# A change to a kernel

A Trainium2 kernel in raw Bass. Each change is traced through the code before it is run; then its result is given, and at the end why.

## The inputs

From the reference program:

~~~python
D_MODEL = 1024
BATCH = 1
SEQ = 512
DEPTH = 2
MIX_WIDTH = D_MODEL
DIFF_HEADS = 4
DIFF_D = D_MODEL // 16
DIFF_DV = 2 * DIFF_D
GLA_HEADS = 4
GLA_DV = D_MODEL // 8
GLA_DK = GLA_DV // 2
GLA_GATE_RANK = 16
GLA_GATE_NORMALIZER = 16.0
GLA_CHUNK = 64
PEER_HEADS = 8
PEER_N_KEYS = 128
PEER_N_EXPERTS = PEER_N_KEYS * PEER_N_KEYS
PEER_D_KEY = 256
PEER_TOPK = 16
PEER_TOKEN_BLOCK = 128
ATTN_Q_BLOCK = 128
RMS_EPS = 1e-6
IN_SIZES = (
    DIFF_HEADS * 2 * DIFF_D,
    DIFF_HEADS * 2 * DIFF_D,
    DIFF_HEADS * DIFF_DV,
    GLA_HEADS * GLA_DK,
    GLA_HEADS * GLA_DK,
    GLA_HEADS * GLA_DV,
    GLA_HEADS * GLA_DV,
    GLA_GATE_RANK,
)
IN_COLS = sum(IN_SIZES)
kernel_name = "hymba_diffattn_gla_peer"
_drawn_inputs = setup_inputs
def setup_inputs(seed: int = 0) -> dict:
    key = jax.random.key(seed)
    ks = jax.random.split(key, 20)
    def nrm(k, shape, scale):
        return jax.random.normal(k, shape, jnp.float32) * scale
    return {
        "x": nrm(ks[0], (BATCH, SEQ, D_MODEL), 1.0),
        "attn_norm_w": 1.0 + nrm(ks[1], (DEPTH, D_MODEL), 0.02),
        "w_in": nrm(ks[2], (DEPTH, D_MODEL, IN_COLS), D_MODEL ** -0.5),
        "diff_q_norm_w": 1.0 + nrm(ks[3], (DEPTH, DIFF_D), 0.02),
        "diff_k_norm_w": 1.0 + nrm(ks[4], (DEPTH, DIFF_D), 0.02),
        "lambda_q1": nrm(ks[5], (DEPTH, DIFF_D), 0.1),
        "lambda_k1": nrm(ks[6], (DEPTH, DIFF_D), 0.1),
        "lambda_q2": nrm(ks[7], (DEPTH, DIFF_D), 0.1),
        "lambda_k2": nrm(ks[8], (DEPTH, DIFF_D), 0.1),
        "diff_out_norm_w": 1.0 + nrm(ks[9], (DEPTH, DIFF_DV), 0.02),
        "gla_gate_w2": nrm(ks[10], (DEPTH, GLA_GATE_RANK, GLA_HEADS * GLA_DK), GLA_GATE_RANK ** -0.5),
        "gla_gate_b": nrm(ks[11], (DEPTH, GLA_HEADS * GLA_DK), 0.01),
        "gla_out_norm_w": 1.0 + nrm(ks[12], (DEPTH, GLA_DV), 0.02),
        "w_out": nrm(ks[13], (DEPTH, MIX_WIDTH, D_MODEL), MIX_WIDTH ** -0.5),
        "ffn_norm_w": 1.0 + nrm(ks[14], (DEPTH, D_MODEL), 0.02),
        "peer_w_q": nrm(ks[15], (DEPTH, D_MODEL, PEER_HEADS * PEER_D_KEY), D_MODEL ** -0.5),
        "peer_sub_keys": nrm(ks[16], (DEPTH, PEER_HEADS, 2, PEER_N_KEYS, PEER_D_KEY // 2),
                             (PEER_D_KEY // 2) ** -0.5),
        "peer_u": nrm(ks[17], (DEPTH, PEER_N_EXPERTS, D_MODEL), D_MODEL ** -0.5),
        "peer_v": nrm(ks[18], (DEPTH, PEER_N_EXPERTS, D_MODEL), PEER_HEADS ** -0.5),
    }
def setup_inputs(seed=0):
    import zlib
    import numpy as np
    out = dict(_drawn_inputs(seed))
    spreads = {}
    factors = {'gla_gate_b': 4.12}
    for name, (base, spread) in spreads.items():
        noise = np.random.default_rng([zlib.crc32(name.encode()), seed]).standard_normal(out[name].shape)
        drawn = base * np.exp(spread * noise) if base else spread * noise
        out[name] = __import__('jax').numpy.asarray(drawn.astype(out[name].dtype))
    for name, factor in factors.items():
        out[name] = (out[name] * factor).astype(out[name].dtype)
    return out
~~~

## The kernel

This version passes the check below. Parts that the changes do not touch are left out, as marked.

~~~python
import math
from contextlib import ExitStack
import concourse.bass as bass
from concourse import mybir
F32 = mybir.dt.float32
U32 = mybir.dt.uint32
ALU = mybir.AluOpType
ACT = mybir.ActivationFunctionType
AX_X = mybir.AxisListType.X
P = 128
EPS = 1e-6
GLA_CHUNK = 64
GATE_NORMALIZER = 16.0
TOPK = 16
HALF = 2
W_COLS = 512
U_RING = 6
V_RING = 6
W_RING = 2
DIAGS = 4
ACT_BANKS = 3
DVE_BANKS = 3
V_EVERY = 8
LEAD = 10
LOWEST = -3.0e38
MASKED = -1.0e30
class Count:
    def __init__(self):
        self.n = {}
    def next(self, name):
        self.n[name] = self.n.get(name, 0) + 1
        return self.n[name]
def trunk(nc, x, attn_norm_w, w_in, q_norm_w, k_norm_w, lq1, lk1, lq2, lk2, diff_norm_w, gate_w2, gate_b,
          gla_norm_w, w_out, ffn_norm_w, w_q, keys_t, peer_u, peer_v, out):
    _, SEQ, D = x.shape
    LAYERS = w_in.shape[0]
    RANK, GK = gate_w2.shape[1:]
    HD = diff_norm_w.shape[1]
    DD = q_norm_w.shape[1]
    QH = D // 2
    HEADS = QH // HD
    GD = GK // HEADS
    PAIRS = HEADS // 2
    KC = D // P
    TILES = SEQ // P
    HALVES = TILES // HALF
    FRONTS = LAYERS * HALVES
    GROUPS = keys_t.shape[2]
    KEYS = keys_t.shape[3]
    PH = GROUPS // 2
    EXPERTS = peer_u.shape[1]
    PROJ_ORDER = (0, 1, 3, 2, 5, 4)
    PROJ = len(PROJ_ORDER)
    GPC = W_COLS // P
    CHUNKS = LAYERS * TILES * PH
    SLOTS = TOPK
    HPC = GPC // 2
    V_DVE = SLOTS // V_EVERY
    V_PE = SLOTS - V_DVE
    HTOK = HALF * P
    SMALL_LOADS = 16 * LAYERS * 11
    u_rows = peer_u.rearrange("l e d -> (l e) d")
    v_rows = peer_v.rearrange("l e d -> (l e) d")
    LAM_INIT = [0.8 - 0.6 * math.exp(-0.3 * l) for l in range(LAYERS)]
    NORM_PARTS = 5
    QK_AT = 2 * 2 * HALF - 1
    QK_FLIP_AT = QK_AT + 8
    LR_AT = QK_AT + 4
    ATTN_AT = QK_FLIP_AT + HALF + 1
    ATTN_STEP = 5
    ATTN_STEPS = HALF * HEADS // 2
    GLA_AT = (LR_AT + 2, LR_AT + 16)
    FINISH_AT = (ATTN_AT + 14, ATTN_AT + 24)
    MIX_AT = (ATTN_AT + 23, FINISH_AT[1] + 5)
    OUT_AT = tuple(p + 2 for p in MIX_AT)
    OUT_STEPS = 2 * D // W_COLS
    STATS_AT = tuple(p + OUT_STEPS for p in OUT_AT)
    MID_STEPS = STATS_AT[1] + 4
    PROJ_STEPS = 2 * PROJ * HALF
    ROUTE_TILE = 5
    ROUTE_STEP = HALF * ROUTE_TILE
    ROUTE_LEAD = 7
    QJ = GROUPS // GPC
    QS = GPC // 2 + HALF
    ROUTE_PARTS = QJ * ROUTE_STEP
    QUERY_AT = STATS_AT[1]
    SIL_AT = (7, 11)
    def product_at(p):
        if p < PROJ_STEPS:
            return ("in", *divmod(p // 2, HALF)) if p % 2 == 0 else None
        for i in range(HALF):
            if p in range(OUT_AT[i], OUT_AT[i] + OUT_STEPS, 2):
                return "out", (p - OUT_AT[i]) // 2, i
        return ("query", 0, 0) if p == QUERY_AT else None
    PRODUCT_PARTS = [2 * (product_at(p) is not None) for p in range(MID_STEPS)]
    PARTS = NORM_PARTS + MID_STEPS + sum(PRODUCT_PARTS) + ROUTE_PARTS
    PARTS_ALONE = PARTS - ROUTE_PARTS + ROUTE_TILE
    tiles = range(HALF)
    groups = [(2 * g, 0, "proj") for g in range(PROJ * HALF)] + [(LR_AT, 1, "lr")]
    groups += [(QK_FLIP_AT + i, 2, "qkT") for i in tiles for _ in range(2)]
    groups += [(ATTN_AT + ATTN_STEP * (s + 1), 3, "aT") for s in range(ATTN_STEPS) for _ in range(2)]
    groups += [(GLA_AT[i] + p, 4 + i, "gla") for i in tiles for p in (4, 4, 7)]
    groups += [(MIX_AT[i], 6, "mixT") for i in tiles for _ in range(2)]
    groups += [(STATS_AT[i] + 2, 7, "h2T") for i in tiles for _ in range(2)]
    groups += [(QUERY_AT, 0, "route"), (QUERY_AT + 2, 1, "route")]
    act_order = ["hT"] * 2 * HALF + [name for _, _, name in sorted(groups)] + ["route"] * (QS * QJ - 2)
    ACT_GROUPS = len(act_order)
    groups = [(OUT_AT[i] + 2 * j, 0, "out") for i in tiles for j in range(OUT_STEPS // 2)]
    groups += [(ATTN_AT + ATTN_STEP * s + h, 3, "attn") for s in range(ATTN_STEPS) for h in (0, 0, 1, 1)]
    groups += [(ATTN_AT + ATTN_STEP * (s + 1) + 2, 3, "attn") for s in range(ATTN_STEPS)]
    groups += [(GLA_AT[i] + p, 4 + i, "gla") for i in tiles for p in (0, 9, 9, 10, 12, 12)]
    dve_order = [name for _, _, name in sorted(groups)]
    DVE_GROUPS = len(dve_order)
    ATTN_DONE = tuple(min(4 * (s + 1), 4 * ATTN_STEPS) + s for s in (HEADS // 2, HEADS))
    def up_to(order, name, n):
        return [at for at, other in enumerate(order) if other == name][n - 1] + 1
    def queried(j):
        return QS * j + GPC // 2 if j else 3
    def scored(j, i):
        return QS * j + GPC // 2 + i + 1 if j else 2 * (i + 1)
    def read(k, name, n):
        return k * DVE_GROUPS + up_to(dve_order, name, n)
    def emptied(k, name, n):
        return k * ACT_GROUPS + up_to(act_order, name, n)
    with ExitStack() as ctx:
        def sb(name, shape, dt=F32):
            return ctx.enter_context(nc.sbuf_tensor(name, shape, dt))
        def sem(name):
            return ctx.enter_context(nc.semaphore(name))
        u_ring = sb("u_ring", [P, U_RING, D])
        v_ring = sb("v_ring", [P, V_RING, D])
        w_ring = sb("w_ring", [P, W_RING, KC, W_COLS])
        xs = sb("xs", [P, TILES, D])
        h2 = sb("h2", [P, TILES, D])
        hT = sb("hT", [P, KC, HTOK])
        mix = sb("mix", [P, HALF, D])
        h1 = mix
# ... lines 138 to 142 left out
        qT = sb("qT", [P, HEADS, HTOK])
        v_nat = sb("v_nat", [P, TILES, QH])
        hT_flat = hT[:, :, :].rearrange("p c t -> p (c t)")
        aT = hT_flat.rearrange("p (h c) -> p h c", h=HEADS)
# ... lines 147 to 152 left out
        lrT = sb("lrT", [RANK + 1, HTOK])
        lam_in = h2[:, TILES - 1, 0:4 * LAYERS * DD].rearrange("p (a l d) -> p a l d", a=4, l=LAYERS)
        lam_sum = sb("lam_sum", [P, 2, LAYERS])
        neg_lam = sb("neg_lam", [P, LAYERS])
# ... lines 157 to 167 left out
        def gla_scratch(t0):
            flat = h2[:, t0:t0 + HALF, :].rearrange("p i d -> p (i d)")
            qd, ki, kdc, sil, qkiT = (flat[:, a:b] for a, b in (
                (0, GK), (GK, 2 * GK), (2 * GK, 4 * GK), (4 * GK, 4 * GK + QH), (4 * GK + QH, 2 * D)))
            return (qd, ki, kdc.rearrange("p (c k) -> p c k", c=2), sil,
                    qkiT.rearrange("p (a t) -> p a t", a=4))
# ... lines 174 to 179 left out
        ms = sb("ms", [P, 2 * 2 * HEADS * HALF])
        rs = sb("rs", [P, 2 * 2 * HEADS * HALF])
        neg_max = sb("neg_max", [P, 4])
        row_sum = sb("row_sum", [P, 4])
        row_inv = sb("row_inv", [P, 4])
        qpT = work[:, 0:2 * GPC * HTOK].rearrange("p (b g c) -> p b g c", b=2, g=GPC)
        scores = mix[:, :, :].rearrange("p i (b g k) -> p i b g k", b=2, k=KEYS)
        free = [2 * GPC * HTOK]
        def scratch(n, dt=F32):
            free[0] += n
            ap = work[:, free[0] - n:free[0]]
            return ap if dt == F32 else ap.bitcast(dt)
        PICKS = HPC * TOPK
        top_s = scratch(GPC * TOPK).rearrange("p (g k) -> p g k", k=TOPK)
        top_i = scratch(GPC * TOPK, U32).rearrange("p (g k) -> p g k", k=TOPK)
        top_f = scratch(GPC * TOPK).rearrange("p (g k) -> p g k", k=TOPK)
        cand = scratch(PICKS * TOPK).rearrange("p (h k) -> p h k", h=HPC)
        best = scratch(PICKS).rearrange("p (h k) -> p h k", h=HPC)
        expo = scratch(PICKS).rearrange("p (h k) -> p h k", h=HPC)
        pos = scratch(PICKS, U32)
        pos_ij = scratch(2 * PICKS, U32).rearrange("p (a k) -> p a k", a=2)
        pos_f = scratch(2 * PICKS).rearrange("p (a k) -> p a k", a=2)
        sel = scratch(2 * PICKS).rearrange("p (a k) -> p a k", a=2)
        pick = scratch(PICKS * TOPK)
        gsum = sb("gsum", [P, HPC])
        gates = sb("gates", [P, TILES, PH, TOPK])
        experts = sb("experts", [P, TILES, PH * TOPK], U32)
        dots = sb("dots", [P, 2, SLOTS])
        acts = sb("acts", [P, 2, SLOTS])
        wts = sb("wts", [P, 2, SLOTS])
        diag = sb("diag", [P, DIAGS, P])
        peer_acc = ctx.enter_context(nc.psum_tensor("peer_acc", [P, D], F32))
        act_bank = [ctx.enter_context(nc.psum_tensor(f"act_bank{i}", [P, 512], F32)) for i in range(ACT_BANKS)]
        dve_bank = [ctx.enter_context(nc.psum_tensor(f"dve_bank{i}", [P, 512], F32)) for i in range(DVE_BANKS)]
        x_loaded = [sem(f"x_loaded{t}") for t in range(TILES)]
        small_loaded = sem("small_loaded")
        attn_w_loaded = sem("attn_w_loaded")
        ffn_w_loaded = sem("ffn_w_loaded")
        keys_loaded = sem("keys_loaded")
        w_loaded = [sem(f"w_loaded{i}") for i in range(W_RING)]
        u_landed = [sem(f"u_landed{i}") for i in range(U_RING)]
        v_landed = [sem(f"v_landed{i}") for i in range(V_RING)]
        stored = sem("stored")
        consts_ready = sem("consts_ready")
        pool_step = sem("pool_step")
        act_step = sem("act_step")
        dve_step = sem("dve_step")
        prep_ready = sem("prep_ready")
        lam_exp = sem("lam_exp")
        act_filled = sem("act_filled")
        act_emptied = sem("act_emptied")
        dve_filled = sem("dve_filled")
        dve_emptied = sem("dve_emptied")
        sums_ready = sem("sums_ready")
        seed_ready = sem("seed_ready")
        squares_ready = sem("squares_ready")
        h1_ready = sem("h1_ready")
        h2_ready = sem("h2_ready")
        qk_ready = sem("qk_ready")
        scores_ready = sem("scores_ready")
        exp_ready = sem("exp_ready")
        a_ready = sem("a_ready")
        soft_ready = sem("soft_ready")
        g_ready = sem("g_ready")
        gla_ready = sem("gla_ready")
# ... lines 245 to 255 left out
        peer_added = sem("peer_added")
        block = ctx.enter_context(nc.Block())
        def by_vector(s):
            return s % V_EVERY == V_EVERY - 1
        def v_count(c, s):
            mine = s // V_EVERY + 1
            return c * V_DVE + mine if by_vector(s) else c * V_PE + s + 1 - s // V_EVERY
        def interleave(front, slot_u, slot_v, begin):
            parts = (None for k in range(FRONTS) for _ in front(k))
            for _ in range(PARTS_ALONE):
                next(parts)
            for s in range(SLOTS):
                slot_u(0, s)
            done = 0
            for n in range(CHUNKS * SLOTS):
                c, s = divmod(n, SLOTS)
                if c + 1 < CHUNKS:
                    slot_u(c + 1, s)
                if s == 0:
                    begin(c)
                due = min(n + 1, LEAD) + (n + 1) * PARTS // (HALF * PH * SLOTS)
                for _ in range(due - done):
                    next(parts, None)
# ... lines 279 to 281 left out
        def _(sp):
            def load_x(t0):
                for t in range(t0, t0 + HALF):
                    sp.dma_start(xs[:, t, :], x[0, t * P:(t + 1) * P, :]).then_inc(x_loaded[t], 16)
# ... lines 286 to 288 left out
            def load_w(n, source):
                if n >= W_RING:
                    sp.wait_ge(*used[n - W_RING])
                sp.dma_start(w_ring[:, n % W_RING], source).then_inc(w_loaded[n % W_RING], 16)
            n = 0
            for k in range(FRONTS):
# ... lines 295 to 302 left out
                used += [(dve_filled, read(k, "out", D // W_COLS + j + 1)) for j in range(D // W_COLS)]
                used += [(act_filled, emptied(k, "route", queried(j))) for j in range(QJ)]
                for j, source in enumerate(sources):
                    load_w(n, source)
                    n += 1
                    if k % HALVES == HALVES - 1 and l + 1 < LAYERS and j == 2:
                        sp.wait_ge(h1_ready, HALF * (k + 1))
                        sp.dma_start(norm_w[:, 0, :], attn_norm_w[l + 1].partition_broadcast(P)).then_inc(attn_w_loaded, 16)
                    if k % HALVES == 0 and l > 0 and j == 2:
                        sp.wait_ge(h2_ready, HALF * k)
                        sp.dma_start(norm_w[:, 1, :], ffn_norm_w[l].partition_broadcast(P)).then_inc(ffn_w_loaded, 16)
                        sp.wait_ge(act_filled, ACT_GROUPS * k)
                        sp.dma_start(keysT[:], keys_t[l]).then_inc(keys_loaded, 16)
                    if k == 0 and j == 1:
                        small = 0
                        for ll in range(LAYERS):
# ... lines 319 to 334 left out
                        sp.dma_start(keysT[:], keys_t[0]).then_inc(keys_loaded, 16)
                        for t0 in range(HALF, TILES, HALF):
                            load_x(t0)
            for t in range(TILES):
                sp.wait_ge(peer_added, (LAYERS - 1) * TILES + t + 1)
                sp.dma_start(out[0, t * P:(t + 1) * P, :], xs[:, t, :]).then_inc(stored, 16)
            sp.wait_ge(stored, 16 * TILES)
        @block.gpsimd
        def _(pool):
            count = Count()
            def link(ins):
                ins.then_inc(pool_step, 1)
                pool.wait_ge(pool_step, count.next("step"))
            def keep(ap, op, base, mult, pattern, fill):
                link(pool.affine_select(out=ap, in_=ap, compare_op=op, fill=fill, base=base,
                                        pattern=pattern, channel_multiplier=mult))
# ... lines 351 to 373 left out
            def gather(table, ring, depth, landed, c, s):
                n = c * SLOTS + s
                tile, head = divmod(c, PH)
                e = head * TOPK + s
                pool.indirect_dma_start(
                    ring[:, n % depth, :], None, table,
                    bass.IndirectOffsetOnAxis(ap=experts[:, tile % TILES, e:e + 1], axis=0),
                ).then_inc(landed[n % depth], 16)
            for c in range(-1, CHUNKS):
                if c + 1 < CHUNKS and (c + 1) % HPC == 0:
                    k, part = divmod(c + 1, HALF * PH)
                    i, head = divmod(part, PH)
                    pool.wait_ge(routed, (k * QJ + head // HPC) * HALF + i + 1)
                for s in range(SLOTS):
                    if c + 1 < CHUNKS:
                        n = (c + 1) * SLOTS + s
                        if n >= U_RING:
                            pool.wait_ge(u_used, n - U_RING + 1)
                        gather(u_rows, u_ring, U_RING, u_landed, c + 1, s)
                    if c >= 0:
                        n = c * SLOTS + s
                        if n >= V_RING:
                            old_c, old_s = divmod(n - V_RING, SLOTS)
                            pool.wait_ge(v_added if by_vector(old_s) else v_used, v_count(old_c, old_s))
                        gather(v_rows, v_ring, V_RING, v_landed, c, s)
        @block.scalar
        def _(act):
            count = Count()
            def link(ins):
                ins.then_inc(act_step, 1)
                act.wait_ge(act_step, count.next("step"))
            def bank():
                n = count.next("bank")
                act.wait_ge(act_filled, n)
                return act_bank[(n - 1) % ACT_BANKS]
            def empty(to, cols=512, rows=P):
                b = bank()
                nc.scalar.activation(to, b[0:rows, 0:cols], ACT.Copy).then_inc(act_emptied, 1)
            def rsqrt_seed(cols, width):
                link(nc.scalar.activation(seed_ln[:, cols], sq[:, cols], ACT.Ln, bias=eps_c[:], scale=1.0 / width))
                nc.scalar.activation(seed[:, cols], seed_ln[:, cols], ACT.Exp, scale=-0.5).then_inc(seed_ready, 1)
            def stats(t, i):
                link(nc.scalar.activation(square[:], xs[:, t, :], ACT.Square, accum_out=sq[:, i:i + 1]))
                rsqrt_seed(slice(i, i + 1), D)
            def empty_hT(i):
                for g in range(2):
                    empty(hT[:, 4 * g:4 * g + 4, i * P:(i + 1) * P])
            act.wait_ge(consts_ready, 1)
            def front(k):
                l, t0 = k // HALVES, (k % HALVES) * HALF
                for p in range(NORM_PARTS):
                    if p < HALF:
                        if l == 0:
                            act.wait_ge(x_loaded[t0 + p], 16)
                        else:
                            act.wait_ge(peer_added, (l - 1) * TILES + t0 + p + 1)
                        stats(t0 + p, p)
                    if p >= 3:
                        empty_hT(p - 3)
                    yield
                for p in range(MID_STEPS):
                    j, i = divmod(p // 2, HALF)
                    if p == 1 and k:
                        act.wait_ge(routed, k * QJ * HALF)
                    if p % 2 == 1 and j < PROJ:
                        source = PROJ_ORDER[j]
                        if source < 2:
                            empty(dqk[:, i, source * QH:(source + 1) * QH])
                        elif source == 2:
                            empty(v_nat[:, t0 + i, :])
                        else:
                            empty(gla_in[:, i, (source - 3) * W_COLS:(source - 2) * W_COLS])
                    if p == QUERY_AT + 1:
                        empty(qpT[:, 0, :, 0:P])
                    for _ in range(PRODUCT_PARTS[p]):
                        yield
                    if p == QUERY_AT + 3:
                        empty(scores[:, 0, 0])
                    if p == LR_AT + 1:
                        empty(lrT[0:RANK, :], HTOK, RANK)
                    i = p - QK_FLIP_AT - 1
                    if 0 <= i < HALF:
                        empty(qT[:, :, i * P:(i + 1) * P])
                        empty(kT[:, :, (t0 + i) * P:(t0 + i + 1) * P])
                    if p in (QK_AT + 1, QK_AT + 3):
                        i = (p - QK_AT) // 2
                        if i:
                            act.wait_ge(sums_ready, count.next("sums"))
                        act.wait_ge(act_emptied, emptied(k, "proj", 2 * HALF))
                        nc.scalar.activation(square[:], dqk[:, i, :], ACT.Square).then_inc(squares_ready, 1)
                    if p == QK_AT + 5:
                        act.wait_ge(sums_ready, count.next("sums"))
                        rsqrt_seed(slice(0, HALF * 4 * HEADS), DD)
                    if p == QK_AT + 6 and k == 0:
                        act.wait_ge(prep_ready, 1)
                        nc.scalar.activation(lam_sum[:], lam_sum[:], ACT.Exp).then_inc(lam_exp, 1)
                    attend(t0, p - ATTN_AT)
                    for i in range(HALF):
                        linear(k, t0, i, p - GLA_AT[i])
                    for i in range(HALF):
                        finish(k, i, p - FINISH_AT[i])
                        if p == MIX_AT[i] + 1:
                            empty_hT(i)
                        if p == STATS_AT[i]:
                            act.wait_ge(dve_emptied, read(k, "out", D // W_COLS * (i + 1)))
                            stats(t0 + i, i)
                        if p == STATS_AT[i] + 3:
                            empty_hT(i)
                    yield
                for p in range(ROUTE_PARTS):
                    if p == 2:
                        empty(qpT[:, 0, :, P:2 * P])
                    if p == 4:
                        empty(scores[:, 1, 0])
                    j, part = divmod(p + ROUTE_LEAD, ROUTE_STEP)
                    if 0 < j < QJ and part in (2, 4):
                        empty(qpT[:, j % 2, part - 2:part, :])
                    if 0 < j < QJ and part == 6:
                        if j >= 2:
                            act.wait_ge(routed, (k * QJ + j - 1) * HALF)
                        for i in range(HALF):
                            empty(scores[:, i, j % 2])
                    n, part = divmod(p, ROUTE_TILE)
                    if part == 3:
                        act.wait_ge(gate_arg, k * QJ * HALF + n + 1)
                        nc.scalar.activation(expo, expo, ACT.Exp).then_inc(gate_exp, 1)
                    yield
            def attend(t0, at):
                step, part = divmod(at, ATTN_STEP)
                if part == 1 and 0 < step <= ATTN_STEPS:
                    i, hg = divmod(step - 1, HEADS // 2)
                    keys = (t0 + i + 1) * P
                    for h in (2 * hg, 2 * hg + 1):
                        empty(aT[:, h, 0:keys], keys)
                if part == 3 and 0 <= step < ATTN_STEPS:
                    keys = (t0 + step // (HEADS // 2) + 1) * P
                    act.wait_ge(scores_ready, count.next("scores"))
# ... lines 511 to 537 left out
            def finish(k, i, part):
                if part == 0:
                    act.wait_ge(dve_emptied, max(read(k, "gla", 6 * (i + 1)),
                                                 read(k, "attn", ATTN_DONE[i])))
                    nc.scalar.activation(square[:], mix[:, i, :], ACT.Square).then_inc(squares_ready, 1)
                if part == 2:
                    act.wait_ge(sums_ready, count.next("sums"))
                    rsqrt_seed(slice(0, 2 * HEADS), HD)
            def begin(c):
                act.wait_ge(u_used, (c + 1) * SLOTS)
                nc.scalar.activation(acts[:, c % 2, :], dots[:, c % 2, :], ACT.Gelu).then_inc(act_ready, 1)
            def slot_v(c, s):
                if s == 0:
                    act.wait_ge(wts_ready, c + 1)
                if by_vector(s):
                    return
                n = v_count(c, s) - 1
                if n >= DIAGS:
                    act.wait_ge(v_used, n - DIAGS + 1)
                nc.scalar.activation(diag[:, n % DIAGS, :], ident[:], ACT.Copy,
                                     scale=wts[:, c % 2, s:s + 1]).then_inc(diag_ready, 1)
            interleave(front, lambda c, s: None, slot_v, begin)
        @block.vector
        def _(dve):
            count = Count()
            def link(ins):
                ins.then_inc(dve_step, 1)
                dve.wait_ge(dve_step, count.next("step"))
            def tell(ins, sem, name):
                ins.then_inc(sem, 1)
                dve.wait_ge(sem, count.next(name))
            def bank():
                n = count.next("bank")
                dve.wait_ge(dve_filled, n)
                return dve_bank[(n - 1) % DVE_BANKS]
            def release(ins):
                tell(ins, dve_emptied, "emptied")
            def rsqrt(cols, width):
                dve.wait_ge(seed_ready, count.next("seed"))
                nc.vector.tensor_scalar(ms[:, cols], sq[:, cols], 1.0 / width, EPS, ALU.mult, ALU.add)
                link(nc.vector.tensor_tensor(rs[:, cols], seed[:, cols], seed[:, cols], ALU.mult))
                link(nc.vector.tensor_tensor(rs[:, cols], rs[:, cols], ms[:, cols], ALU.mult))
                link(nc.vector.tensor_scalar(rs[:, cols], rs[:, cols], -0.5, 1.5, ALU.mult, ALU.add))
                link(nc.vector.tensor_tensor(rs[:, cols], rs[:, cols], seed[:, cols], ALU.mult))
            def norm(to, t, i, weight, ready, name):
                rsqrt(slice(i, i + 1), D)
                tell(nc.vector.scalar_tensor_tensor(out=to, in0=xs[:, t, :], scalar=rs[:, i:i + 1], in1=weight,
                                                    op0=ALU.mult, op1=ALU.mult), ready, name)
            def over(ap, n, w):
                return ap.unsqueeze(2).to_broadcast([P, n, w])
            def each(ap, n, w):
                return ap.unsqueeze(1).to_broadcast([P, n, w])
            def prepare():
                dve.wait_ge(small_loaded, SMALL_LOADS)
                for a in range(2):
                    link(nc.vector.tensor_tensor(lam_in[:, 2 * a], lam_in[:, 2 * a], lam_in[:, 2 * a + 1], ALU.mult))
                    ins = nc.vector.tensor_reduce(lam_sum[:, a, :], lam_in[:, 2 * a], op=ALU.add, axis=AX_X)
                    if a == 0:
                        link(ins)
                ins.then_inc(prep_ready, 1)
                for l in range(LAYERS):
                    link(nc.vector.tensor_scalar_mul(qk_w[:, l, 0, :], qk_w[:, l, 0, :], DD ** -0.5))
                    link(nc.vector.tensor_scalar_mul(head_w[:, l, 0, :], head_w[:, l, 0, :], 1.0 - LAM_INIT[l]))
            dve.wait_ge(consts_ready, 1)
            def first8(values, tops, index, n):
                for g in range(n):
                    ins = nc.vector.max(tops[:, g, 0:8], values[:, g, :])
                link(ins)
                for g in range(n):
                    nc.vector.max_index(index[:, g, 0:8], tops[:, g, 0:8], values[:, g, :])
                for g in range(n):
                    ins = nc.vector.match_replace(values[:, g, :], tops[:, g, 0:8], values[:, g, :], LOWEST)
                link(ins)
            def next8(values, tops, index, n):
                for g in range(n):
                    ins = nc.vector.max(tops[:, g, 8:16], values[:, g, :])
                link(ins)
                for g in range(n):
                    ins = nc.vector.max_index(index[:, g, 8:16], tops[:, g, 8:16], values[:, g, :])
                link(ins)
            def front(k):
# ... lines 619 to 621 left out
                for p in range(NORM_PARTS):
                    if 1 <= p <= HALF:
                        norm(h1[:, p - 1, :], t0 + p - 1, p - 1, norm_w[:, 0, :], h1_ready, "h1")
                    yield
                if k % HALVES == 0 and l > 0:
                    link(nc.vector.memset(state[:, 0], 0.0))
                if k == 0:
                    prepare()
                for p in range(MID_STEPS):
                    for i in range(HALF):
                        j, odd = divmod(p - OUT_AT[i] - 1, 2)
                        if 0 <= j < D // W_COLS and not odd:
                            b = bank()
                            v = xs[:, t0 + i, j * W_COLS:(j + 1) * W_COLS]
# ... lines 636 to 646 left out
                    if p in (QK_AT + 7, QK_AT + 8):
# ... lines 648 to 650 left out
                        for j in range(2):
# ... lines 652 to 655 left out
                            else:
                                tell(ins, qk_ready, "qk")
                    if p == QK_AT + 9 and k == 0:
                        dve.wait_ge(lam_exp, 1)
                        link(nc.vector.tensor_tensor(neg_lam[:], lam_sum[:, 1, :], lam_sum[:, 0, :], ALU.subtract))
                        for ll in range(LAYERS):
                            link(nc.vector.tensor_scalar_add(neg_lam[:, ll:ll + 1], neg_lam[:, ll:ll + 1],
                                                             -LAM_INIT[ll]))
                    attend(k, l, t0, p - ATTN_AT)
                    for i in range(HALF):
                        linear(k, t0, i, p - GLA_AT[i])
                    for i in range(HALF):
                        finish(l, t0, i, p - FINISH_AT[i])
                        if p == STATS_AT[i] + 1:
                            dve.wait_ge(ffn_w_loaded, 16 * (l + 1))
                            norm(h2[:, t0 + i, :], t0 + i, i, norm_w[:, 1, :], h2_ready, "h2")
                    yield
                for p in range(ROUTE_PARTS):
                    n, part = divmod(p, ROUTE_TILE)
                    j, i = divmod(n, HALF)
                    route(k, l, t0, i, j, part)
                    yield
            def attend(k, l, t0, at):
                step, part = divmod(at, ATTN_STEP)
                keys = (t0 + step // (HEADS // 2) + 1) * P
                now = 0 <= step < ATTN_STEPS
                if at == 1:
                    dve.wait_ge(act_emptied, emptied(k, "qkT", 2 * HALF))
                if part in (1, 2) and now:
                    for m in (2 * part - 2, 2 * part - 1):
                        b = bank()
                        release(nc.vector.tensor_tensor(probs[:, m, 0:keys], b[:, 0:keys],
                                                        causal[:, SEQ - keys:], ALU.add))
                    if part == 2:
                        tell(nc.vector.tensor_reduce(neg_max[:], probs[:, :, 0:keys], op=ALU.max, axis=AX_X,
                                                     negate=True), scores_ready, "scores")
                if part == 3 and 0 < step <= ATTN_STEPS:
                    i, hg = divmod(step - 1, HEADS // 2)
                    b = bank()
                    release(nc.vector.tensor_copy(mix[:, i, hg * 2 * HD:(hg + 1) * 2 * HD], b[:, 0:2 * HD]))
                if part == 4 and now:
                    dve.wait_ge(exp_ready, count.next("exp"))
                    link(nc.vector.reciprocal(row_inv[:], row_sum[:]))
# ... lines 699 to 760 left out
            def finish(l, t0, i, part):
# ... lines 762 to 770 left out
                if part == 4:
# ... lines 772 to 774 left out
                    tell(nc.vector.tensor_tensor(mix[:, i, QH:D], mix[:, i, QH:D], sil, ALU.mult), mix_ready, "mix")
            def route(k, l, t0, i, j, part):
                t, heads = t0 + i, slice(j * HPC, (j + 1) * HPC)
                square_of = [P, HPC, TOPK, TOPK]
# ... lines 779 to 782 left out
                def looked_up(c):
                    link(nc.vector.tensor_tensor(flat, over(pos_f[:, c, :], PICKS, TOPK),
                                                 each(iota[:], PICKS, TOPK), ALU.is_equal))
                    link(nc.vector.tensor_tensor(four, four, fs[:, :, c, :].unsqueeze(2).to_broadcast(square_of),
                                                 ALU.mult))
                    link(nc.vector.tensor_reduce(sel[:, c, :], flat, op=ALU.add, axis=AX_X))
                if part == 0:
                    dve.wait_ge(act_emptied, emptied(k, "route", scored(j, i)))
                    first8(scores[:, i, j % 2], top_s, top_i, GPC)
                if part == 1:
# ... lines 793 to 799 left out
                    first8(cand, best, best_pos, HPC)
                    next8(cand, best, best_pos, HPC)
                    tell(nc.vector.tensor_tensor(expo, best, over(best[:, :, 0], HPC, TOPK), ALU.subtract),
                         gate_arg, "gate_arg")
                if part == 3:
                    nc.vector.tensor_scalar(pos_ij[:, 0, :], pos, 4, None, ALU.logical_shift_right)
                    link(nc.vector.tensor_scalar(pos_ij[:, 1, :], pos, TOPK - 1, None, ALU.bitwise_and))
                    link(nc.vector.tensor_copy(pos_f, pos_ij))
                    looked_up(0)
                if part == 4:
                    looked_up(1)
                    dve.wait_ge(gate_exp, (k * QJ + j) * HALF + i + 1)
                    link(nc.vector.tensor_reduce(gsum[:], expo, op=ALU.add, axis=AX_X))
                    link(nc.vector.reciprocal(gsum[:], gsum[:]))
                    link(nc.vector.tensor_tensor(gates[:, t, heads], expo, over(gsum[:], HPC, TOPK), ALU.mult))
                    link(nc.vector.scalar_tensor_tensor(out=sel[:, 0, :], in0=sel[:, 0, :], scalar=float(KEYS),
                                                        in1=sel[:, 1, :], op0=ALU.mult, op1=ALU.add))
                    tell(nc.vector.tensor_scalar_add(experts[:, t, j * PICKS:(j + 1) * PICKS], sel[:, 0, :],
                                                     float(l * EXPERTS)), routed, "routed")
            def add_tile(tile):
                dve.wait_ge(v_used, (tile + 1) * PH * V_PE)
                v = xs[:, tile % TILES, :]
                tell(nc.vector.tensor_tensor(v, v, peer_acc[:], ALU.add), peer_added, "peer_added")
            def begin(c):
                if c % PH == 0 and c > 0:
                    add_tile(c // PH - 1)
                tile, head = divmod(c, PH)
                dve.wait_ge(act_ready, c + 1)
                tell(nc.vector.tensor_tensor(wts[:, c % 2, :], acts[:, c % 2, :], gates[:, tile % TILES, head, :],
                                             ALU.mult), wts_ready, "wts")
            def slot_u(c, s):
                tile, n = c // PH, c * SLOTS + s
                dve.wait_ge(u_landed[n % U_RING], 16 * (n // U_RING + 1))
                row = u_ring[:, n % U_RING, :]
                tell(nc.vector.scalar_tensor_tensor(
                    out=row, in0=row, scalar=1.0, in1=h2[:, tile % TILES, :],
                    op0=ALU.mult, op1=ALU.mult, accum_out=dots[:, c % 2, s:s + 1]), u_used, "u_used")
            def slot_v(c, s):
                if not by_vector(s):
                    return
                tile, n = c // PH, c * SLOTS + s
                dve.wait_ge(v_landed[n % V_RING], 16 * (n // V_RING + 1))
                v = xs[:, tile % TILES, :]
                tell(nc.vector.scalar_tensor_tensor(out=v, in0=v_ring[:, n % V_RING, :],
                                                    scalar=wts[:, c % 2, s:s + 1], in1=v,
                                                    op0=ALU.mult, op1=ALU.add), v_added, "v_added")
            interleave(front, slot_u, slot_v, begin)
            add_tile(LAYERS * TILES - 1)
        @block.tensor
        def _(pe):
            count = Count()
            weights = [0]
            def fill_act():
                n = count.next("act")
                if n > ACT_BANKS:
                    pe.wait_ge(act_emptied, n - ACT_BANKS)
                return act_bank[(n - 1) % ACT_BANKS]
            def fill_dve():
                n = count.next("dve")
                if n > DVE_BANKS:
                    pe.wait_ge(dve_emptied, n - DVE_BANKS)
                return dve_bank[(n - 1) % DVE_BANKS]
            def all_emptied():
                pe.wait_ge(act_emptied, count.n["act"])
            def flip(blocks):
                b = fill_act()
                for j, block_ in enumerate(blocks):
                    ins = nc.tensor.transpose(b[:, j * P:(j + 1) * P], block_, ident[:])
                ins.then_inc(act_filled, 1)
            def next_weights():
                n = weights[0]
                weights[0] += 1
                pe.wait_ge(w_loaded[n % W_RING], 16 * (n // W_RING + 1))
                return w_ring[:, n % W_RING]
            def flip_tile(source):
                for g in range(2):
                    flip([source[:, (4 * g + j) * P:(4 * g + j + 1) * P] for j in range(4)])
            def product(b, i, w, half):
                for c in range(half * KC // 2, (half + 1) * KC // 2):
                    ins = nc.tensor.matmul(b[:], hT[:, c, i * P:(i + 1) * P], w[:, c, :],
                                           start=(c == 0), stop=(c == KC - 1))
                return ins
            pe.wait_ge(consts_ready, 1)
            def front(k):
# ... lines 884 to 891 left out
                for p in range(MID_STEPS):
                    if product_at(p):
                        kind, j, i = product_at(p)
                        if kind == "query":
                            pe.wait_ge(act_emptied, emptied(k, "h2T", 2))
                            w = next_weights()
                            b = fill_act()
                            query(b, w, 0, 0)
                            yield
                            query(b, w, 0, 1).then_inc(act_filled, 1)
                            yield
                        else:
                            if kind == "in":
                                if i == 0:
                                    w = next_weights()
                                b, filled = fill_act(), act_filled
                            else:
                                if i == 0:
                                    w_of_out.append(next_weights())
                                w = w_of_out[j]
                                if j == 0:
                                    pe.wait_ge(act_emptied, emptied(k, "mixT", 2 * (i + 1)))
                                b, filled = fill_dve(), dve_filled
                            product(b, i, w, 0)
                            yield
                            product(b, i, w, 1).then_inc(filled, 1)
                            yield
                    if p == LR_AT:
                        pe.wait_ge(small_loaded, SMALL_LOADS)
                        b_lr = fill_act()
                        for c in range(KC):
                            ins = nc.tensor.matmul(b_lr[0:RANK, 0:HTOK], w_lr[:, l, c, :], hT[:, c, :],
                                                   start=(c == 0), stop=(c == KC - 1))
                        ins.then_inc(act_filled, 1)
                    i = p - QK_FLIP_AT
                    if 0 <= i < HALF:
                        pe.wait_ge(qk_ready, k * HALF + i + 1)
                        for j in range(2):
                            flip([dqk[:, i, j * QH + h * P:j * QH + (h + 1) * P] for h in range(HEADS)])
                    attend(k, t0, p - ATTN_AT)
                    for i in range(HALF):
                        linear(k, l, t0, i, p - GLA_AT[i])
                    for i in range(HALF):
                        if p == MIX_AT[i]:
                            pe.wait_ge(mix_ready, k * HALF + i + 1)
                            flip_tile(mix[:, i, :])
                        if p == QUERY_AT + 2 and i == 0:
                            pe.wait_ge(keys_loaded, 16 * (l + 1))
                            pe.wait_ge(act_emptied, emptied(k, "route", 1))
                            score(0, 0)
                        if p == STATS_AT[i] + 2:
                            pe.wait_ge(h2_ready, k * HALF + i + 1)
                            flip_tile(h2[:, t0 + i, :])
                    yield
                for p in range(ROUTE_PARTS):
                    if p == 0:
                        pe.wait_ge(act_emptied, emptied(k, "h2T", 2 * HALF))
                        b = fill_act()
                        query(b, w, 1, 0)
                    if p == 1:
                        query(b, w, 1, 1).then_inc(act_filled, 1)
                    if p == 3:
                        pe.wait_ge(act_emptied, emptied(k, "route", 3))
                        score(0, 1)
                    j, part = divmod(p + ROUTE_LEAD, ROUTE_STEP)
                    if 0 < j < QJ and part < GPC:
                        if part == 0:
                            w = next_weights()
                        g, s = divmod(part, 2)
                        if s == 0:
                            b = fill_act()
                        for c in range(KC):
                            ins = nc.tensor.matmul(b[:, s * HTOK:(s + 1) * HTOK], w[:, c, part * P:(part + 1) * P],
                                                   hT[:, c, :], start=(c == 0), stop=(c == KC - 1))
                        if s == 1:
                            ins.then_inc(act_filled, 1)
                    if 0 < j < QJ and part == GPC + 1:
                        pe.wait_ge(act_emptied, emptied(k, "route", queried(j)))
                        for i in range(HALF):
                            score(j, i)
                    yield
            def query(b, w, i, half):
                for g in range(half * GPC // 2, (half + 1) * GPC // 2):
                    for c in range(KC):
                        ins = nc.tensor.matmul(b[:, g * P:(g + 1) * P], w[:, c, g * P:(g + 1) * P],
                                               hT[:, c, i * P:(i + 1) * P], start=(c == 0), stop=(c == KC - 1))
                return ins
            def score(j, i):
                b = fill_act()
                for g in range(GPC):
                    ins = nc.tensor.matmul(b[:, g * P:(g + 1) * P], qpT[:, j % 2, g, i * P:(i + 1) * P],
                                           keysT[:, GPC * j + g, :], start=True, stop=True)
                ins.then_inc(act_filled, 1)
            def attend(k, t0, at):
                step, part = divmod(at, ATTN_STEP)
                last_i, last_hg = divmod(step - 1, HEADS // 2)
                last_tile = t0 + last_i
                after = 0 < step <= ATTN_STEPS
                if part == 0 and after:
                    pe.wait_ge(a_ready, k * ATTN_STEPS + step)
                    for h in range(2):
                        flip([probs[:, 2 * h, j * P:(j + 1) * P] for j in range(last_tile + 1)])
                if at == 0:
                    pe.wait_ge(act_emptied, emptied(k, "qkT", 2 * HALF))
                if part < 2 and 0 <= step < ATTN_STEPS:
                    i, hg = divmod(step, HEADS // 2)
                    keys = (t0 + i + 1) * P
                    h = 2 * hg + part
                    for m in range(2):
                        rows = slice(m * DD, (m + 1) * DD)
                        b = fill_dve()
                        nc.tensor.matmul(b[:, 0:keys], qT[rows, h, i * P:(i + 1) * P], kT[rows, h, 0:keys],
                                         start=True, stop=True).then_inc(dve_filled, 1)
                if part == 2 and after:
                    pe.wait_ge(act_emptied, emptied(k, "aT", 2 * step))
                    b = fill_dve()
# ... lines 1008 to 1014 left out
            def linear(k, l, t0, i, part):
                T = k * HALF + i
# ... lines 1017 to 1054 left out
                if part == 12:
# ... lines 1056 to 1061 left out
                    for c in range(2):
                        toks = slice(c * GLA_CHUNK, (c + 1) * GLA_CHUNK)
                        for pair in range(PAIRS):
                            ins = nc.tensor.matmul(b[toks, pair * 2 * HD:(pair + 1) * 2 * HD], qkiT[:, pair, toks],
                                                   state[:, c, pair, :], start=False,
                                                   stop=(c == 1 and pair == PAIRS - 1), skip_group_check=True)
                    ins.then_inc(dve_filled, 1)
            def slot_v(c, s):
                if by_vector(s):
                    return
                tile, head = divmod(c, PH)
                n = c * SLOTS + s
                e = head * TOPK + s
                last = head == PH - 1 and v_count(c, s) == (c + 1) * V_PE
                if e == 0 and tile > 0:
                    pe.wait_ge(peer_added, tile)
                pe.wait_ge(v_landed[n % V_RING], 16 * (n // V_RING + 1))
                pe.wait_ge(diag_ready, v_count(c, s))
                for j in range(D // 512):
                    ins = nc.tensor.matmul(peer_acc[:, j * 512:(j + 1) * 512], diag[:, (v_count(c, s) - 1) % DIAGS, :],
                                           v_ring[:, n % V_RING, j * 512:(j + 1) * 512],
                                           start=(e == 0), stop=last)
                ins.then_inc(v_used, 1)
            interleave(front, lambda c, s: None, slot_v, lambda c: None)
_NAMES = ["x", "attn_norm_w", "w_in", "diff_q_norm_w", "diff_k_norm_w", "lambda_q1", "lambda_k1", "lambda_q2",
          "lambda_k2", "diff_out_norm_w", "gla_gate_w2", "gla_gate_b", "gla_out_norm_w", "w_out", "ffn_norm_w",
          "peer_w_q", "peer_sub_keys", "peer_u", "peer_v"]
def kernel(**inputs):
# ... lines 1090 to 1095 left out
    for name in _NAMES:
# ... lines 1097 to 1102 left out
        args.append(nc.dram_tensor(f"in_{name}", a.shape, _mybir.dt.from_np(a.dtype), kind="ExternalInput").ap())
    shape = tuple(inputs["x"].shape)
    args.append(nc.dram_tensor("out_0", shape, _mybir.dt.float32, kind="ExternalOutput").ap())
# ... lines 1106 to 1109 left out
~~~

## The check

Each version is built for the chip and then run in the instruction-level simulator with its race detector on. The run must end, and the outputs must be finite and agree with the reference within bounds. A version can fail by a data race, a semaphore race, a deadlock, NaN or inf, wrong values, a read of memory that it has not written, or a refusal by the build. The simulator fills memory that was never written with NaN and refuses most reads of bytes that still belong to an earlier tile.

## Change 1, to the kernel above

~~~diff
--- before.py
+++ after.py
@@ -18,8 +18,8 @@
 V_RING = 6
 W_RING = 2
 DIAGS = 4
-ACT_BANKS = 3
-DVE_BANKS = 3
+ACT_BANKS = 2
+DVE_BANKS = 2
 V_EVERY = 8
 LEAD = 10
 LOWEST = -3.0e38
@@ -209,6 +209,7 @@
         wts = sb("wts", [P, 2, SLOTS])
         diag = sb("diag", [P, DIAGS, P])
         peer_acc = ctx.enter_context(nc.psum_tensor("peer_acc", [P, D], F32))
+        h_now = ctx.enter_context(nc.psum_tensor("h_now", [P, D], F32))
         act_bank = [ctx.enter_context(nc.psum_tensor(f"act_bank{i}", [P, 512], F32)) for i in range(ACT_BANKS)]
         dve_bank = [ctx.enter_context(nc.psum_tensor(f"dve_bank{i}", [P, 512], F32)) for i in range(DVE_BANKS)]
         x_loaded = [sem(f"x_loaded{t}") for t in range(TILES)]
@@ -829,10 +830,12 @@
                                              ALU.mult), wts_ready, "wts")
             def slot_u(c, s):
                 tile, n = c // PH, c * SLOTS + s
+                if n % (PH * SLOTS) == 0:
+                    link(nc.vector.tensor_copy(h_now[:], h2[:, tile % TILES, :]))
                 dve.wait_ge(u_landed[n % U_RING], 16 * (n // U_RING + 1))
                 row = u_ring[:, n % U_RING, :]
                 tell(nc.vector.scalar_tensor_tensor(
-                    out=row, in0=row, scalar=1.0, in1=h2[:, tile % TILES, :],
+                    out=row, in0=row, scalar=1.0, in1=h_now[:],
                     op0=ALU.mult, op1=ALU.mult, accum_out=dots[:, c % 2, s:s + 1]), u_used, "u_used")
             def slot_v(c, s):
                 if not by_vector(s):
~~~

### Trace

1. Hunks in order.
 - `ACT_BANKS`, `DVE_BANKS`: 3 to 2. This alters both PSUM rings and the thresholds in `fill_act`/`fill_dve`.
 - `h_now`: new PSUM tensor, [128,1024] fp32.
 - `slot_u`: at each tile's first row it copies `h2[:, tile % TILES, :]` to `h_now` on the vector engine; `in1` now reads `h_now`.

2. Space: 1024 fp32 is 4 KiB, two 2 KiB banks. `peer_acc` 2 + `h_now` 2 + 2 + 2 = 8 banks, the PSUM page's limit in the Trainium skill. It fits exactly.

3. Is the new operand legal and written in time? The Trainium skill's PSUM page lets VectorE write 4-byte dtypes and take one tensor input from PSUM. Here `in0=row` is SBUF and only `in1=h_now[:]` is PSUM. `n % (PH * SLOTS) == 0` holds at n=0, 128, 256, each before that tile's first row. `link` waits for the copy. The prior tile's last row was waited on by `tell(..., u_used, "u_used")`, so the overwrite is ordered. The copy's source `h2` was finished by `tell(..., h2_ready, "h2")` on the same engine. This closes on values and races.

4. Can PE now block for a bank whose emptying lies later in another engine's stream? With two banks, fill n waits for `act_emptied >= n - 2`. Constants: HEADS=4, QK_AT=7, LR_AT=11, QK_FLIP_AT=15, ATTN_AT=18, GLA_AT=(13,27), STATS_AT=(47,53), MID_STEPS=57. PARTS = 5+57+34+40 = 136; PARTS_ALONE = 101.

5. Activation fills near the GLA start, by p: 15 qkT×2; 16 proj c, qkT d,e; 17 gla f,g (GLA_AT[0]+4, twice); 18 proj h. Formerly h waited for e, emptied at ACT p=17 by `i = p - QK_FLIP_AT - 1`. Now h waits for f. The activation engine's `linear` is left out, so f's exact emptying part is not printed. The printed empties of lr, qkT, aT, mixT and h2T come one p after the fill, which would put f at p=18, after the two product yields.

6. In front 0 these parts run under PARTS_ALONE with no slots, so ACT reaches p=18's third part freely. The earlier case, c waiting for the first qkT of p=15, also resolves there: ACT reaches p=16's third part without c.

7. Front 1 runs among slots. Index: p=2q begins at 5+4q, so p=18 takes indices 41, 42, 43. Total parts after step n: 101 + min(n+1,10) + (n+1)*136//256. Step 126 gives 178, step 127 179, step 128 179, step 129 180. Subtracting 136, front 1 runs index 41 at step 126, 42 at 127, and 43 at 129.

8. Follow PE: at step 126 index 41 calls `product_at(18)` and `fill_act` for h, waiting on f. The remainder of `interleave` is left out; `slot_v` naturally follows the parts, as the lead-in puts `slot_u` and `begin` before them. Step 126 is c=7, s=14, the tile's last PE slot (s=15 is `by_vector`). Its `v_used` increment is thus behind the blocked fill: the count is 8·14−1 = 111.

9. Follow DVE: step 128 calls `begin(8)`, hence `add_tile(0)`, `dve.wait_ge(v_used, (tile + 1) * PH * V_PE)` = 112. It cannot pass, so `wts_ready` stays at 8.

10. Follow ACT: `begin(8)` needs only dots, already computable. `slot_v` at step 128 waits `wts_ready` >= 9. Index 43, where f would be emptied, belongs to step 129. PE waits for ACT, ACT for DVE, DVE for PE: a cycle. DIAGS=4 does not help, since the `wts_ready` wait comes first.

11. Was this cycle possible before? With three banks h needed e, emptied by ACT at index 40, before either step 127 or 128. The extra bank supplied exactly that slack.

12. Other places. At p=16 in front 1, c waits across two parts, about four steps; DIAGS allows four PE slots ahead, and no tile edge lies between. On the DVE ring, p=25 has three fills, the last needing DVE p=26; the tile edges fall after indices 42 and 110, away from it. In route, queries are emptied at parts 2 and 4, scores at part 6, before the reuse at the next part 0; the edge at route p=15 meets no such wait.

13. Weighing: the new PSUM operand is sound and values should hold. The smaller activation ring is the risk: a bank wait in front 1 straddles the first tile's `add_tile`. It depends on the omitted `linear` emptying f one p late and the omitted `slot_v` following the parts, both in line with the printed pattern. If f were emptied within p=17 the cycle would vanish. The forecast is a hang in front 1.

Verdict before the run: it deadlocks (chance of passing: 27 in 100).

### Result

The version deadlocked.

~~~text
DeadlockException: Deadlock detected!
simulate(): machine quiescent with 22 timeline(s) still parked — deadlock:
  Core 0: ACT waits for DVE, DVE waits for PE, PE waits for ACT.
  Core 0: ACT is stuck at I-8983 (EventSemaphore, just before kernel.py:558): wts_ready (Sem152) is 8 and must be >= 9. DVE I-12847 (TensorTensor, kernel.py:829) would add 1, but comes 2 instructions after I-12844, where DVE is stuck; 55 more instructions would add to it.
  Core 0: DVE is stuck at I-12844 (TensorTensor, kernel.py:823): v_used (Sem154) is 111 and must be >= 112. PE I-19993 (Matmult, kernel.py:1084) would add 1, but comes 6 instructions after I-19986, where PE is stuck; 784 more instructions would add to it.
  Core 0: PE is stuck at I-19986 (Matmult, kernel.py:882): act_emptied (Sem130) is 77 and must be >= 78. ACT I-8988 (Activation, kernel.py:527) would add 1, but comes 5 instructions after I-8983, where ACT is stuck; 158 more instructions would add to it.
  Core 0: PL is stuck at I-1358 (RegisterMove, just before kernel.py:379): v_used (Se
~~~

## Trying a fix

Steps 7 to 10 found it: ACT's `wts_ready` 8 against 9, DVE's `v_used` 111 against 112, PE's `act_emptied` 77 against 78. `ACT_BANKS = 2` set it off. With all eight banks taken, the repair can place indices 41 and 43 so that they do not straddle the edge; `LEAD` does.

~~~diff
--- before.py
+++ after.py
@@ -22,5 +22,5 @@
 DVE_BANKS = 2
 V_EVERY = 8
-LEAD = 10
+LEAD = 11
 LOWEST = -3.0e38
 MASKED = -1.0e30
~~~

With 11, front 1 runs indices 41, 42, 43 at steps 124, 126, 127. ACT frees the bank after three slots, within `DIAGS`, before `wts_ready` 9 is needed. The other two-part wait, 37 to 39, spans steps 116 to 120. The route edge separates index 110 from 112, where no printed bank wait crosses. Later fronts repeat this alignment, and PSUM stays at eight banks. The remaining risk is a bank emptied later than expected in the left-out `linear`. Chance of passing: 84 in 100.

The patched version passed the check.

The patched version ran to the end with outputs in bounds; it was not run on a chip. The patch cures this cycle by placement: both PSUM rings keep two banks and `h_now` stays. It gives up no printed overlap, but the cure holds only for this alignment of parts and tile edges, which a later change to `PARTS` or `LEAD` could undo. The forecast's emptying at index 43 rested on the left-out `linear`, and the order of `slot_v` after the parts on the left-out end of `interleave`. With `LEAD = 11` the route edge falls directly between indices 111 and 112: index 111 runs at step 255 and index 112 at step 257. No other printed place needs mending.

## Why change 1 failed

The deciding rule is the code's own waits: a producer may block on a bank only if its emptying does not lie behind a wait that needs the producer's later work. Before the change the third bank protected the projection at p=18, since its fill then waited for a `qkT` flip, emptied before the tile edge. A chip would hang too: the Trainium skill's page on debugging hangs names unsatisfiable semaphore waits as a cause.

The trace in hindsight. Steps 7 to 10 decided it and hold: recounting gives totals of 178, 179, 179 and 180 for steps 126 to 129, with the tile edge at step 128.

Steps 5 and 8 rested on left-out lines: `gla` emptied one p late, and `slot_v` after the parts. The first result supports both, since PE lacked exactly the first `gla` group, its emptying lay beyond ACT's `wts_ready` wait, and `v_used` stopped one short. Step 3's values and step 2's eight banks are borne out by the patched version, which passed. It also got past the places of step 12, though with each part moved one index against the tile edges.

To carry over. When a shared PSUM ring loses a bank, recount which group each fill now waits for, and place that group's emptying in the other engine's interleaved order, especially where a tile edge makes the engines wait on each other.
